# A change to a kernel

A Trainium2 kernel in Tile. Each change is traced through the code before it is run; then its result is given, and at the end why.

## The inputs

From the reference program:

~~~python
D_MODEL = 1024
BATCH = 1
SEQ = 512
DEPTH = 1
DEC_BATCH = 1
DEC_SEQ = 512
PAST_LEN = 128
N_MEM = 256
EPS = 1e-6
S5_WIDTH = D_MODEL // 2
S5_GROUP = 16
S5_GROUPS = S5_WIDTH // S5_GROUP
S5_STATE = 64
DIFF_HEADS = 4
DIFF_DH = D_MODEL // 16
DIFF_VDH = 2 * DIFF_DH
DIFF_QK_WIDTH = 2 * DIFF_HEADS * DIFF_DH
DIFF_WIDTH = DIFF_HEADS * DIFF_VDH
X_HEADS = 4
X_DH = D_MODEL // 8
X_WIDTH = X_HEADS * X_DH
BRANCH_WIDTH = D_MODEL // 2
N_BRANCH = 3
D_FF = -(-8 * D_MODEL // (3 * 256)) * 256
ROPE_THETA = 500000.0
ROPE_DIM = DIFF_DH // 4
Q_BLOCK = 128
IN_SPLITS = (S5_WIDTH,
             S5_WIDTH + DIFF_QK_WIDTH,
             S5_WIDTH + 2 * DIFF_QK_WIDTH,
             S5_WIDTH + 2 * DIFF_QK_WIDTH + DIFF_WIDTH,
             S5_WIDTH + 2 * DIFF_QK_WIDTH + DIFF_WIDTH + X_WIDTH)
IN_COLS = IN_SPLITS[-1] + N_BRANCH * D_MODEL
kernel_name = 'hybrid_s5_diffattn_memory_encoder'
~~~

The reference program's inputs, by name, type and shape:

~~~text
x_prompt: float32 [1, 512, 1024]
x_sample: float32 [1, 512, 1024]
mem_prompt: float32 [1, 256, 1024]
mem_sample: float32 [1, 256, 1024]
norm_mix: float32 [1, 1024]
norm_mem: float32 [1, 1024]
w_in: float32 [1, 1024, 5632]
s5_lambda_re: float32 [1, 2, 32, 64]
s5_lambda_im: float32 [1, 2, 32, 64]
s5_log_step: float32 [1, 2, 32]
s5_b_re: float32 [1, 2, 32, 64, 16]
s5_b_im: float32 [1, 2, 32, 64, 16]
s5_c_re: float32 [1, 2, 32, 16, 64]
s5_c_im: float32 [1, 2, 32, 16, 64]
s5_d: float32 [1, 512]
s5_w_glu: float32 [1, 512, 512]
s5_b_glu: float32 [1, 512]
diff_lambda_q1: float32 [1, 64]
diff_lambda_k1: float32 [1, 64]
diff_lambda_q2: float32 [1, 64]
diff_lambda_k2: float32 [1, 64]
diff_subln: float32 [1, 128]
w_mem_kv: float32 [1, 1024, 1024]
w_up: float32 [1, 3, 512, 1024]
w_out: float32 [1, 1024, 1024]
norm_ffn: float32 [1, 1024]
w_ffn_in: float32 [1, 1024, 5632]
w_ffn_out: float32 [1, 2816, 1024]
norm_final: float32 [1024]
~~~

## The kernel

This version passes the check below. Parts that the changes do not touch are left out, as marked.

~~~python
import math
from contextlib import ExitStack, contextmanager
import numpy as np
import concourse.bass as bass
import concourse.tile as tile
from concourse import mybir
from concourse._compat import with_exitstack
F32 = mybir.dt.float32
F32R = mybir.dt.float32r
I32 = mybir.dt.int32
AF = mybir.ActivationFunctionType
ALU = mybir.AluOpType
AX = mybir.AxisListType
PSUM = bass.MemoryType.PSUM
DRAM = bass.MemoryType.DRAM
P = 128
L = 512
DM = 1024
KD = DM // P
NS = 2
NT = NS * L
EPS = 1e-6
NMEM = 256
FF = 2816
KFF = FF // P
T = 8
NC = L // T
G = 32
VISITS = ((0, 0, 2), (1, 0, 3), (2, 0, 3), (3, 0, 4), (0, 2, 5), (1, 3, 6), (2, 3, 6), (3, 4, 7), (0, 5, 9), (1, 6, 9),
          (2, 6, 9), (3, 7, 9))
NPAIR = 9
NPREP = (16, 28)
NG = (7, 6, 3)
NWARM = 10
SCAN = (33, 40, 47, 53, 60)
ROUND = 12582912.0
# ... lines 37 to 39 left out
    def __init__(self, tc, eng):
        self.tc, self.eng, self.on = tc, eng, False
    def put(self, ins):
        if self.on:
            self.tc.keep_in_program_order(ins)
        return ins
    def matmul(self, *args, **kw):
        return self.put(self.eng.matmul(*args, **kw))
    def transpose(self, *args, **kw):
        return self.put(self.eng.transpose(*args, **kw))
@with_exitstack
def encoder(ctx: ExitStack, tc: tile.TileContext, a, out):
    nc = tc.nc
    V, S, PO, PE = nc.vector, nc.scalar, nc.gpsimd, InOrder(tc, nc.tensor)
    cst = ctx.enter_context(tc.tile_pool(name="cst", bufs=1))
    edge = ctx.enter_context(tc.tile_pool(name="edge", bufs=1, side="right"))
    pad_r = edge.tile([P, 248], F32, name="pad_r")
    V.memset(pad_r, 0.0)
    wp = ctx.enter_context(tc.tile_pool(name="wp", bufs=2))
    rp = ctx.enter_context(tc.tile_pool(name="rp", bufs=2))
    V.memset(rp.tile([P, 184], F32, name="pad_c", bufs=1), 0.0)
    pools = {}
    def open_tags(es, side=None, **tags):
        for tag, n in tags.items():
            pools[tag] = es.enter_context(tc.tile_pool(name=tag, bufs=n, side=side, reuse_waits="tile"))
    def open_banks(**tags):
        bank_es.close()
        for tag, n in tags.items():
            pools[tag] = bank_es.enter_context(tc.tile_pool(name=tag, bufs=n, space=PSUM, reuse_waits="tile"))
# ... lines 69 to 72 left out
    drp = ctx.enter_context(tc.tile_pool(name="drp", bufs=1, space=DRAM))
    def slot(tag, shape=(P, NT), dt=F32, name="sl"):
        return pools[tag].tile(list(shape), dt, tag=tag, name=name)
    def bank(tag="mm"):
        return pools[tag].tile([P, 512], F32, tag=tag, name="bk" + tag)
    def aux():
        return bank("tr")
    ident = cst.tile([P, P], F32, name="ident")
    vec = cst.tile([P, N_VEC], F32, name="vec")
    nc.scalar.dma_start(vec, a["vecs"])
    onec = cst.tile([P, 2], F32, name="onec")
    V.memset(onec, 1.0)
    V.memset(cst.tile([P, 8], F32, name="pad_l"), 0.0)
    epsc = cst.tile([P, 1], F32, name="epsc")
    S.activation(out=epsc, in_=onec[:, 0:1], func=AF.Sqrt)
    S.activation(out=epsc, in_=onec[:, 0:1], func=AF.Copy, scale=EPS)
    def vcol(name, i=0):
        o = VEC[name][0] + i
        return vec[:, o : o + 1]
    def split(hi, lo, src, scale=None):
        if scale is None:
            h = S.copy(hi, src)
            l_ = V.tensor_tensor(out=lo, in0=src, in1=hi.bitcast(F32), op=ALU.subtract)
        else:
            h = S.activation(out=hi, in_=src, func=AF.Copy, scale=scale)
            l_ = V.scalar_tensor_tensor(out=lo, in0=src, scalar=scale, in1=hi.bitcast(F32), op0=ALU.mult, op1=ALU.subtract)
        return h, l_
    last_w = last_s = None
    def weight(src, n=DM, tag=None):
        nonlocal last_w, last_s
        wf = wp.tile([P, DM], F32, tag="wf", name="wf")
        last_w = nc.sync.dma_start(wf[:, :n], src)
        wh, wl = (slot(tag, dt=F32R, name=n_) if tag else wp.tile([P, DM], F32R, tag=n_, name=n_) for n_ in ("wh", "wl"))
        last_s = split(wh[:, :n], wl[:, :n], wf[:, :n])
        return wh, wl
    last_mm = None
    def mm3(outs, wh, wl, xs, k, nk):
        nonlocal last_mm
        ws = slice(k * P, (k + 1) * P)
        for s, (xh, xl) in enumerate(xs):
            PE.matmul(outs[s], wh[:, ws], xh, start=(k == 0), stop=False)
            PE.matmul(outs[s], wh[:, ws], xl, start=False, stop=False)
        for s, (xh, xl) in enumerate(xs):
            last_mm = PE.matmul(outs[s], wl[:, ws], xh, start=False, stop=(k == nk - 1))
    def proj(src, hi, lo, nk=KD, seqs=(0, 1)):
        wh, wl = weight(src, nk * P)
        outs = []
        for s in seqs:
            cs = slice(s * L, (s + 1) * L)
            outs.append(bank())
            for k in range(nk):
                mm3(outs[-1:], wh, wl, [(hi[k][:, cs], lo[k][:, cs])], k, nk)
        return outs
    def sum_sq(acc, x_, first, n=L, eng=PO):
        if first:
            S.square(acc[:, :n], x_)
        else:
            sq = rp.tile([P, L], F32, tag="nsq", name="nsq", bufs=2)
            S.square(sq[:, :n], x_)
            eng.tensor_tensor(out=acc[:, :n], in0=acc[:, :n], in1=sq[:, :n], op=ALU.add)
    def new_acc():
        return rp.tile([P, L], F32, tag="acc", name="acc", bufs=2)
    def rstd(acc, n, nt=4):
        ss = aux()
        for t in range(nt):
            PE.matmul(ss[:, t : t + 1], acc[:, t * P : (t + 1) * P], onec[:, 0:1], start=(t == 0), stop=(t == nt - 1))
        return factor(ss, n, nt)
    def factor(ss, n, nt=4, bias=epsc):
        rs = rp.tile([P, 4], F32, tag="rs", name="rs", bufs=4)
        S.activation(out=rs[:, :nt], in_=ss[:, :nt], func=AF.Sqrt, scale=1.0 / n, bias=bias)
        V.reciprocal(rs[:, :nt], rs[:, :nt])
        bc = aux()
        for t in range(nt):
            PE.transpose(bc[:, t * P : (t + 1) * P], rs[:, t : t + 1].broadcast_to([P, P]), ident)
        return rs, bc
    open_banks(mm=4, tr=4)
    bD = drp.tile([3, 4, P, NT], F32, name="bD")
    gD = drp.tile([24, P, NT], F32, name="gD")
    mD = drp.tile([4, P, 2, L], F32, name="mD")
    yD = drp.tile([512, T, NS, NC], F32, name="yD")
    uD = drp.tile([512, T, NS, NC], F32, name="uD")
# ... lines 154 to 161 left out
    def mem_part(i):
        mt_ = slot("ld", [P, 2, L], name="mt")
        for j in range(2):
            nc.sync.dma_start(mt_[:, j], a["memT"][:, 2 * i + j, :])
            split(mh[i][:, j, :], ml[i][:, j, :], mt_[:, j, :], scale=vcol("norm_mem", 2 * i + j))
    last_sq = None
    def sums(src, tag="wb", ss=None, ts=range(4)):
        nonlocal last_sq
        if ss is None:
            ss = rp.tile([P, 4], F32, tag="ss", name="ss", bufs=3)
        for t in ts:
            tk = slot(tag, [P, DM], name="tk")
            nc.sync.dma_start(tk, src[t])
            last_sq = S.activation(out=tk, in_=tk, func=AF.Square, accum_out=ss[:, t : t + 1])
        return ss
    xt = [slot("su", [P, KD, L], name="xt0"), [slot("wb", [P, 2, L], name="xt1") for _ in range(4)]]
    xt = [[xt[0][:, k] for k in range(KD)], [xt[1][k // 2][:, k % 2] for k in range(KD)], xt[0], xt[1]]
    def x_load(s, ts=range(4)):
        for i in ts:
            nc.sync.dma_start(xt[2][:, 2 * i : 2 * i + 2] if s == 0 else xt[3][i], a["xT"][s, :, 2 * i : 2 * i + 2, :])
    def x_norm(s, bc, ks):
        cs = slice(s * L, (s + 1) * L)
        for k in ks:
            x_ = xt[s][k]
            V.scalar_tensor_tensor(out=x_, in0=x_, scalar=vcol("norm_mix", k), in1=bc, op0=ALU.mult, op1=ALU.mult)
            S.copy(xh[k][:, cs], x_)
            V.tensor_tensor(out=xl[k][:, cs], in0=x_, in1=xh[k].bitcast(F32)[:, cs], op=ALU.subtract)
# ... lines 189 to 208 left out
    def mem_v(c, w):
        wh, wl = w
        if c == 0:
            ob.extend(bank() for _ in range(4))
        for im in [(i,) for i in range(4)] if c == 3 else [range(4)]:
            for n, (x_, w_) in enumerate(((mhk, wh), (mlk, wh), (mhk, wl))):
                for kt in (2 * c, 2 * c + 1):
                    wsl = slice((kt % 2) * L, (kt % 2) * L + L)
                    for i in im:
                        PE.matmul(ob[i], x_[kt][:, i * P : (i + 1) * P], w_[:, wsl], start=(kt == 0 and n == 0),
                                  stop=(kt == KD - 1 and n == 2))
    def queued():
        return tc.issue_after(last_w.ins)
    @contextmanager
    def yielding(sp):
        with tc.issue_after(sp[0].ins), tc.issue_after(sp[1].ins):
            yield
# ... lines 226 to 228 left out
    wf = wp.tile([P, DM], F32, tag="wf", name="wf")
    wh, wl = (wp.tile([P, DM], F32R, tag=n_, name=n_) for n_ in ("wh", "wl"))
# ... lines 231 to 249 left out
    norm = []
    mem_k(2, mw[2], lambda: norm.append(factor(ss0, DM)[1]))
    mw.append(weight(a["w_mv"][0]))
    with queued():
# ... lines 254 to 295 left out
    def x_of(k, s):
        return xh[k][:, s * L : (s + 1) * L], xl[k][:, s * L : (s + 1) * L]
# ... lines 298 to 310 left out
    def behind():
        return tc.issue_after(last_mm.ins)
    def gates(n):
        for _ in range(n):
            t = next(todo)
            o = proj(a["w_in"][20 + t], xh, xl)
            gt = slot("ld", name="gt")
            for s in range(NS):
                cs = slice(s * L, (s + 1) * L)
                S.activation(out=gt[:, cs], in_=o[s], func=AF.Tanh, scale=0.5)
            nc.sync.dma_start(gD[t], gt)
    next(s5)
# ... lines 323 to 336 left out
    rpp = res_.enter_context(tc.tile_pool(name="rope", bufs=1, side="right", reuse_waits="tile"))
    rope = []
    for nm in ("c", "s"):
        r_ = rpp.tile([P, L], F32, tag=f"r{nm}", name=f"r{nm}")
# ... lines 341 to 344 left out
    wD = {(m, p): drp.tile([P, n, 2, P], F32, name=f"wD{m}_{p}") for m, p, n in pieces if n}
    def raw_in(raw, m, p, whole=True):
        f = slice(2 * p * P, (2 * p + 2) * P)
        nc.sync.dma_start(raw[:, 1:3], a["w_fo"][m, :, f].rearrange("p (a n) -> p a n", n=P))
        if whole:
            return nc.sync.dma_start(raw[:, 0::3], a["w_fo"][m + 4, :, f].rearrange("p (a n) -> p a n", n=P))
        f = slice((2 * p + 1) * P, (2 * p + 2) * P)
        return nc.sync.dma_start(raw[:, 3], a["w_fo"][m + 4, :, f])
    def raw_sums(raw):
        a21, a11, a12, a22 = (raw[:, i] for i in range(4))
        PO.tensor_tensor(out=a22, in0=a21, in1=a22, op=ALU.add)
        PO.tensor_tensor(out=a21, in0=a11, in1=a21, op=ALU.subtract)
        PO.tensor_tensor(out=a11, in0=a22, in1=a11, op=ALU.subtract)
        return PO.tensor_tensor(out=a12, in0=a12, in1=a11, op=ALU.subtract)
    def prepare(es_, todo_):
        pq = es_.enter_context(tc.tile_pool(name="pq", bufs=1, side="right", reuse_waits="tile"))
        raws = []
        def load():
            if len(raws) < len(todo_):
                raws.append(pq.tile([P, 4, P], F32, tag="raw", name="raw", bufs=4))
                with queued():
                    raw_in(raws[-1], *todo_[len(raws) - 1][:2])
        def part(n_, j, w_):
            m, p, _ = todo_[n_]
            k = w_.shape[1]
            hl = pq.tile([P, k, 2, P], F32R, tag=f"hl{k}", name="hl", bufs=k // 2)
            split(hl[:, :, 0], hl[:, :, 1], w_, scale=0.5)
            nc.sync.dma_start(wD[m, p][:, j : j + k], hl.bitcast(F32))
        for _ in range(3):
            load()
        yield
        for n_, (m, p, k) in enumerate(todo_):
            load()
            if k == 7:
                part(n_, 4, raws[n_][:, 1:4])
            if k == 7 or n_ == 0:
                raw_sums(raws[n_])
                yield
            part(n_, 0, raws[n_])
            if n_ + 1 < len(todo_) and todo_[n_ + 1][2] == 4:
                raw_sums(raws[n_ + 1])
            yield
    def half_piece(behind_=()):
        with ExitStack() as es_:
            for i_ in behind_:
                es_.enter_context(tc.issue_after(i_.ins))
            return next(prep, None)
# ... lines 392 to 395 left out
    for t in range(4):
# ... lines 397 to 402 left out
        V.tensor_tensor(out=ut, in0=ut, in1=yt, op=ALU.mult)
        S.activation(out=ut, in_=ut, func=AF.Tanh, scale=math.sqrt(2.0 / math.pi))
        V.scalar_tensor_tensor(out=yt, in0=ut, scalar=1.0, in1=yt, op0=ALU.add, op1=ALU.mult)
        for s in range(NS):
            split(*(z_[t][:, s * L : (s + 1) * L].rearrange("p (j c) -> p j c", j=T) for z_ in (zh, zl)), yt[:, :, s, :], scale=0.5)
        zs.append(yt)
    gates(NG[2])
    with behind():
        mrs = cst.tile([P, 4], F32, name="mrs")
# ... lines 412 to 415 left out
    bh = rp.tile([P, 4], F32, tag="bh", name="bh")
    V.tensor_scalar_mul(bh, vec[:, VEC["s5_b_glu"][0] : VEC["s5_b_glu"][0] + 4], 0.5)
    for t in range(4):
        o = proj(a["w_glu"][t], zh, zl, 4)
        sg = slot("zt", name="sg")
        for s in range(NS):
            S.activation(out=sg[:, s * L : (s + 1) * L], in_=o[s], func=AF.Tanh, scale=0.5, bias=bh[:, t : t + 1])
        for s in range(NS):
            g_ = sg[:, s * L : (s + 1) * L].rearrange("p (j c) -> p j c", j=T)
# ... lines 425 to 428 left out
    def softmax_parts(pool, col, sc, n, scale, nm, sums=None, bufs=2):
        nonlocal last_x
        nb = col.tile([P, 1], F32, tag=nm + "nb", name="nb")
        V.tensor_reduce(out=nb, in_=sc, axis=AX.X, op=ALU.max, negate=True)
        if scale != 1.0:
            V.tensor_scalar_mul(nb, nb, scale)
        e = pool.tile([P, n], F32, tag=nm + "e", name="e", bufs=bufs)
        sm = col.tile([P, 1], F32, tag=nm + "s", name="sm") if sums is None else sums
        last_x = S.activation(out=e, in_=sc, func=AF.Exp, bias=nb, scale=scale, accum_out=sm)
        if sums is not None:
            return e, sm
        r = col.tile([P, 1], F32, tag=nm + "r", name="r")
# ... lines 441 to 445 left out
    g04 = cst.tile([P, 1], F32, name="g04")
    V.tensor_scalar_mul(g04, vcol("diff_subln"), 0.5 * (1.0 - LAMBDA_INIT))
    mkh, mkl, mvh, mvl = [], [], [], []
    def memory(i):
# ... lines 450 to 452 left out
        if i < 2:
            V.tensor_tensor(out=mt_, in0=mt_, in1=mbc.unsqueeze(1).broadcast_to([P, 2, L]), op=ALU.mult)
            split(th, tl, mt_)
        else:
            for j in range(2):
                split(th[:, j], tl[:, j], mt_[:, j], scale=mrs[:, 2 * i - 4 + j : 2 * i - 3 + j])
        if i < 2:
            mkh.extend(th[:, j] for j in range(2))
# ... lines 461 to 466 left out
    open_banks(mm=2, sc=3, tr=2, oo=1)
    open_tags(phase, xT=4)
    xa = phase.enter_context(tc.tile_pool(name="xa", bufs=2, reuse_waits="tile"))
    xcol = phase.enter_context(tc.tile_pool(name="xcol", bufs=2, reuse_waits="tile"))
    pes = ExitStack()
    prep = prepare(pes, pieces[: NPREP[0]])
    next(prep)
    queue = []
    owed = 0
    def fill(n):
        nonlocal owed
        owed += n
        while owed > 0 and queue:
            r = next(queue[0], None)
            if r is None:
                queue.pop(0)
            else:
                owed -= r
        if not queue:
            owed = 0
    def finish(g):
        while any(g is g_ for g_ in queue):
            fill(1)
    def units(src, hi, lo, use, nk=KD):
        wh, wl = weight(src, nk * P)
        for s in range(NS):
            cs = slice(s * L, (s + 1) * L)
            o = bank()
            for k in range(nk):
                mm3([o], wh, wl, [(hi[k][:, cs], lo[k][:, cs])], k, nk)
                if k == nk - 1:
                    use(s, o)
                if k % 2 == 1:
                    yield 6
    def gate_units():
        t = next(todo)
        gt = slot("ld", name="gt")
        def use(s, o):
            S.activation(out=gt[:, s * L : (s + 1) * L], in_=o, func=AF.Tanh, scale=0.5)
        yield from units(a["w_in"][20 + t], xh, xl, use)
        nc.sync.dma_start(gD[t], gt)
    def v_units(hf, res):
        ws = [weight(a["w_v"][hf, c]) for c in range(2)]
        for s in range(NS):
            vh, vl = (slot("v2" if hf == 1 and s == 0 else "v", [P, 4, 256], F32R, n_) for n_ in ("vh", "vl"))
            for i2 in range(2):
                ob = bank()
                for kt in range(KD):
                    wh, wl = ws[kt // 4]
                    wsl = slice(kt % 4 * 256, kt % 4 * 256 + 256)
                    for i in range(2):
                        dst = ob[:, i * 256 : i * 256 + 256]
                        tk = slice(s * L + (2 * i2 + i) * P, s * L + (2 * i2 + i + 1) * P)
                        PE.matmul(dst, xh[kt][:, tk], wh[:, wsl], start=(kt == 0 and i == 0), stop=False)
                        PE.matmul(dst, xh[kt][:, tk], wl[:, wsl], start=False, stop=False)
                        PE.matmul(dst, xl[kt][:, tk], wh[:, wsl], start=False, stop=(kt == KD - 1 and i == 1))
                    if kt == KD - 1:
                        split(*(v_[:, 2 * i2 : 2 * i2 + 2, :].rearrange("p t n -> p (t n)") for v_ in (vh, vl)), ob)
                    if kt % 2 == 1:
                        yield 6
            res.append((vh, vl))
    qs, qs_in = {}, []
    def xq_units(h):
        def use(s, o):
            qs[h, s] = tuple(xa.tile([P, L], F32R, tag=n_, name=n_, bufs=3) for n_ in ("qh", "ql"))
            qs_in[:] = split(*qs[h, s], o)
        return units(a["w_in"][16 + h], xh, xl, use)
    v0, v1, dq0 = [], [], {}
    for _ in xq_units(0):
# ... lines 536 to 539 left out
    lp = phase.enter_context(tc.tile_pool(name="lam", bufs=1, reuse_waits="tile"))
    lv = lp.tile([P, 4, 64], F32, tag="lv", name="lv", bufs=1)
    nc.sync.dma_start(lv, a["lamv"])
    V.tensor_tensor(out=lv[:, 0:2, :], in0=lv[:, 0:2, :], in1=lv[:, 2:4, :], op=ALU.mult)
    ld = lp.tile([P, 2], F32, tag="ld", name="ld", bufs=1)
    V.tensor_reduce(out=ld, in_=lv[:, 0:2, :], axis=AX.X, op=ALU.add)
    le = exp_small(nc, lp, ld, 2)
    nlam = cst.tile([P, 1], F32, name="nlam")
    V.tensor_scalar(out=nlam, in0=le[:, 1:2], scalar1=1.0, scalar2=-LAMBDA_INIT, op0=ALU.mult, op1=ALU.add)
    V.tensor_tensor(out=nlam, in0=nlam, in1=le[:, 0:1], op=ALU.subtract)
    xq = {h: xq_units(h) for h in range(1, 4)}
    queue += [xq[1], gate_units(), xq[2], xq[3], v_units(0, v0), gate_units(), units(a["w_in"][4], xh, xl, dq0.__setitem__)]
    PE.on = True
    steps = [(h, s, lt) for h in range(4) for s in range(NS) for lt in range(4)]
    es, pT = {}, {}
    AHEAD = 2
    for i in range(-AHEAD, len(steps) + 1):
        if i + AHEAD < len(steps):
            h, s, lt = steps[i + AHEAD]
            if h and s == lt == 0:
                finish(xq[h])
            ms = slice(s * NMEM, (s + 1) * NMEM)
            qh, ql = (q_[:, lt * P : (lt + 1) * P] for q_ in qs[h, s])
            sc = bank("sc")
            PE.matmul(sc[:, :NMEM], qh, mkh[h][:, ms], start=True, stop=False)
            PE.matmul(sc[:, :NMEM], qh, mkl[h][:, ms], start=False, stop=False)
            PE.matmul(sc[:, :NMEM], ql, mkh[h][:, ms], start=False, stop=True)
            e, r = softmax_parts(xa, xcol, sc[:, :NMEM], NMEM, P ** -0.5, "x", bufs=3)
            last_e = last_x, V.tensor_scalar_mul(e, e, r)
            es[i + AHEAD] = e
        fill(9 if i == 0 else 5)
        if 0 <= i < len(steps):
            h, s, lt = steps[i]
            if lt == 0:
                pT[h, s] = tuple(slot("xT", [P, 2, L], F32R, n_) for n_ in ("xpTh", "xpTl"))
            e = es.pop(i)
            tr = aux()
            for j in range(2):
                PE.transpose(tr[:, j * P : (j + 1) * P], e[:, j * P : (j + 1) * P], ident)
            split(*(p_[:, :, lt * P : (lt + 1) * P] for p_ in pT[h, s]), tr[:, : 2 * P].rearrange("p (j q) -> p j q", j=2))
        fill(5 if i < len(steps) else 15)
        if i > 0 and steps[i - 1][2] == 3:
            h, s, _ = steps[i - 1]
            pTh, pTl = pT.pop((h, s))
            oo = bank("oo")
            hs = slice(h * P, (h + 1) * P)
            for j in range(2):
                PE.matmul(oo, mvh[s][:, j, hs], pTh[:, j, :], start=(j == 0), stop=False)
                PE.matmul(oo, mvh[s][:, j, hs], pTl[:, j, :], start=False, stop=False)
                PE.matmul(oo, mvl[s][:, j, hs], pTh[:, j, :], start=False, stop=(j == 1))
            osb = xa.tile([P, L], F32, tag="osb", name="xosb", bufs=1)
            S.copy(osb, oo)
            nc.sync.dma_start(bD[2, h, :, s * L : (s + 1) * L], osb)
        half_piece(last_e)
    while queue:
        fill(6)
    assert next(prep, None) is None
    pes.close()
    phase.close()
    open_banks(mm=2, sc=2, tr=1, oo=1)
    open_tags(phase, v2=2, qk=12, pL=3, pH=1)
    aes = ExitStack()
    ap_ = aes.enter_context(tc.tile_pool(name="att", bufs=2, reuse_waits="tile"))
    acol = aes.enter_context(tc.tile_pool(name="acol", bufs=2, reuse_waits="tile"))
    mask = [(i + 8) if i < 8 else (i - 8 if i < 16 else i) for i in range(32)]
    MAPS = (slice(0, 64), slice(64, P))
    turned, turn_no = [], 0
    def settle(upto=None):
        while turned and (upto is None or turned[0][0] <= upto):
            turned.pop(0)[1]()
    def rotated(is_q):
        hl = tuple(slot("qk", [P, NT], F32R, n_) for n_ in ("rh", "rl"))
        def use(s, o):
            settle()
            hi, lo = (t_[:, s * L : (s + 1) * L] for t_ in hl)
            t1 = ap_.tile([P, L], F32, tag="t1", name="t1", bufs=1)
            V.tensor_tensor(out=t1, in0=o, in1=rope[0], op=ALU.mult)
            t2 = ap_.tile([P, L], F32, tag="t2", name="t2", bufs=1)
            V.stream_shuffle(t2, o, mask)
            PO.tensor_tensor(out=t2, in0=t2, in1=rope[1], op=ALU.mult)
            PO.tensor_tensor(out=t1, in0=t1, in1=t2, op=ALU.add)
            turned.append((turn_no, lambda: split(hi, lo, t1, scale=0.125 if is_q else None)))
        return hl, use
    qk = {}
    def qk_units(h, is_q):
        qk[h, is_q], use = rotated(is_q)
        yield from units(a["w_in"][(4 if is_q else 8) + h], xh, xl, use)
    mg = [None] * KD
    mgh, mgl = [None] * KD, [None] * KD
    def merge_load(n, t):
        yt = slot("ld", name="yt")
        nc.sync.dma_start(yt, bD[n, t])
        return yt
    def merge_split(b, n, t, tag, yt):
        h_, l_ = (slot(tag, [P, NT], F32R, f"{n_}{t}") for n_ in ("yh", "yl"))
        split(h_, l_, yt, scale=(0.125, None, 0.5)[n])
        b[0][t], b[1][t] = h_, l_
    def merge_units(n, b, m, first=False, last=False):
        gt = slot("ld", name="gl")
        nc.sync.dma_start(gt, gD[n * KD + m])
        if first:
            mg[m] = slot("mg", name=f"mg{m}")
        def use(s, o):
            cs = slice(s * L, (s + 1) * L)
            dst = mg[m] if first else gt
            V.scalar_tensor_tensor(out=dst[:, cs], in0=gt[:, cs], scalar=1.0, in1=o, op0=ALU.add, op1=ALU.mult)
        yield from units(a["w_up"][n, m], *b, use, 4)
        if not first:
            PO.tensor_tensor(out=mg[m], in0=mg[m], in1=gt, op=ALU.add)
        if last:
            mgh[m] = slot("ms", [P, NT], F32R, f"mgh{m}")
            mgl[m] = slot("ms", [P, NT], F32R, f"mgl{m}")
            split(mgh[m], mgl[m], mg[m])
    mes, zes = ExitStack(), ExitStack()
    b0, b1, b2 = (([None] * 4, [None] * 4) for _ in range(3))
    b2_in = []
    b1_in = []
    def merges():
        res_.close()
        xp_es.close()
        open_tags(mes, side="right", mg=8, y=8)
        for m in range(KD):
            yield from merge_units(0, b0, m, first=True)
            if 3 <= m < 7:
                with tc.issue_after(last_s[0].ins):
                    merge_split(b2, 2, m - 3, "y", b2_in[m - 3])
            if 2 <= m < 6:
                b2_in.append(merge_load(2, m - 2))
        for m in range(KD):
            yield from merge_units(2, b2, m)
            if m == 2:
                open_tags(zes, side="right", z=4)
            if m in (2, 3):
                merge_split(b1, 1, m - 2, "z", merge_load(1, m - 2))
            elif m in (4, 5):
                b1_in.append(merge_load(1, m - 2))
    qk[0, True], use = rotated(True)
    for s in range(NS):
        use(s, dq0[s])
    for g_ in (qk_units(0, False), qk_units(1, True)):
        for _ in g_:
            pass
    dk = {h: qk_units(h, False) for h in range(1, 4)}
    v1_ = v_units(1, v1)
    queue += [gate_units(), dk[1], qk_units(2, True), gate_units(), dk[2], v1_, qk_units(3, True), gate_units(), dk[3],
              gate_units(), merges()]
    s0, ss, osb = {}, {}, {}
    pl, ods = {}, {}
    eD = drp.tile([16, 4, 4, 32, 2 * P], F32, name="eD")
    def scores(i):
        nonlocal last_e
        h, s, qt = steps[i]
        cs = slice(s * L, (s + 1) * L)
        if h and s == qt == 0:
            finish(dk[h])
        if s == qt == 0:
            settle()
        if qt == 0:
            s0[h, s] = acol.tile([P, 4], F32, tag="s0", name="s0", bufs=3)
        (qh, ql), (kh, kl) = qk[h, True], qk[h, False]
        sc = [pools["sc"].tile([P, 2, L], F32, tag="sc", name="bksc") for _ in range(2)]
        for t in range(2):
            qs_ = slice(s * L + (qt + t) * P, s * L + (qt + t + 1) * P)
            for q_, k_ in ((qh, kh), (qh, kl), (ql, kh)):
                for mp, rows in enumerate(MAPS):
                    PE.matmul(sc[t][:, mp], q_[rows, qs_], k_[rows, cs], start=(k_ is kh and q_ is qh), stop=(q_ is ql))
        eT = ap_.tile([P, 4, 4, 2, 32], F32, tag="eT", name="eT", bufs=1)
        for t in range(2):
            nb = acol.tile([P, 2], F32, tag="dnb", name="nb")
            V.tensor_reduce(out=nb, in_=sc[t], axis=AX.X, op=ALU.max, negate=True)
            e0, e1 = (ap_.tile([P, L], F32, tag=f"d{mp}e", name="e", bufs=2 - mp) for mp in range(2))
            sm0, sm1 = s0[h, s][:, qt + t : qt + t + 1], acol.tile([P, 1], F32, tag="ds", name="sm")
            S.activation(out=e0, in_=sc[t][:, 0], func=AF.Exp, bias=nb[:, 0:1], accum_out=sm0)
            last_x = S.activation(out=e1, in_=sc[t][:, 1], func=AF.Exp, bias=nb[:, 1:2], accum_out=sm1)
            r1 = acol.tile([P, 1], F32, tag="dr", name="r")
            V.reciprocal(r1, sm1)
            V.scalar_tensor_tensor(out=r1, in0=r1, scalar=nlam, in1=sm0, op0=ALU.mult, op1=ALU.mult)
            V.scalar_tensor_tensor(out=e0, in0=e1, scalar=r1, in1=e0, op0=ALU.mult, op1=ALU.add)
# ... lines 718 to 723 left out
    def turn(u):
        lo, hi = pl[u], slot("pH", [P, 4, 2 * P], F32R, "pH")
        split(hi, lo, lo.bitcast(F32))
        pT[u] = tuple(t_.rearrange("p g (j n) -> p j g n", j=4) for t_ in (hi, lo))
    def outputs(u):
        h, s, qt = steps[2 * u]
        if h == 2 and s == 0:
            finish(v1_)
        vh, vl = (v1 if h >= 2 else v0)[s]
        vs = slice((h % 2) * P, (h % 2) * P + P)
        pH, pL = pT.pop(u)
        if qt == 0:
            ods[h, s] = bank("oo")
            osb[h, s] = rp.tile([P, L], F32, tag="nsq", name="osb", bufs=2)
        cs = slice(qt * P, (qt + 2) * P)
        od = ods[h, s][:, cs]
        for j in range(4):
            PE.matmul(od, vh[:, j, vs], pH[:, j, :], start=(j == qt == 0), stop=False)
            PE.matmul(od, vh[:, j, vs], pL[:, j, :], start=False, stop=False)
            PE.matmul(od, vl[:, j, vs], pH[:, j, :], start=False, stop=(j == 3 and qt == 2))
        if qt == 2:
            for a_ in range(2):
# ... lines 746 to 748 left out
    def squares(i):
        h, s, _ = steps[i]
        tr = aux()
        ss[h, s] = rp.tile([P, 4], F32, tag="ss", name="ss", bufs=3)
        for t in range(4):
            PE.transpose(tr[:, t * P : (t + 1) * P], osb[h, s][:, t * P : (t + 1) * P], ident)
        sq = new_acc()
        for t in range(4):
            S.activation(out=sq[:, t * P : (t + 1) * P], in_=tr[:, t * P : (t + 1) * P], func=AF.Square,
                         accum_out=ss[h, s][:, t : t + 1])
        V.scalar_tensor_tensor(out=s0[h, s], in0=s0[h, s], scalar=EPS * P, in1=s0[h, s], op0=ALU.mult, op1=ALU.mult)
        V.tensor_tensor(out=ss[h, s], in0=ss[h, s], in1=s0[h, s], op=ALU.add)
    def normed(i):
        h, s, _ = steps[i]
        _, bc = factor(ss[h, s], P, bias=0.0)
        V.scalar_tensor_tensor(out=osb[h, s], in0=osb[h, s], scalar=g04, in1=bc, op0=ALU.mult, op1=ALU.mult)
        nc.sync.dma_start(bD[1, h, :, s * L : (s + 1) * L], osb[h, s])
    n, first = len(steps), {}
    for i in range(-1, n + 4):
        if i % 2 and i + 1 < n:
            scores(i + 1)
        fill(10 if i < n - 1 else 16)
        settle(turn_no - 2)
        turn_no += 1
        fill(10)
        settle(turn_no - 2)
        turn_no += 1
        if i % 2 and 2 < i <= n + 1:
            outputs(i // 2 - 1)
        if i % 2 == 0 and 1 < i <= n:
            turn(i // 2 - 1)
        if 2 < i <= n + 2 and steps[i - 3][2] == 3:
            squares(i - 3)
        if i > 3 and steps[i - 4][2] == 3:
            normed(i - 4)
        if i in (17, 19, 21, 23):
            t = (0, 1, 3, 2)[(i - 17) // 2]
            with yielding(last_e):
                merge_split(b0, 0, t, "v" if t == 3 else "qk", first[t])
        if i in (15, 17, 19, 21):
            t = (0, 1, 3, 2)[(i - 15) // 2]
            first[t] = merge_load(0, t)
    aes.close()
    while queue:
        fill(24)
    assert next(todo, None) is None
    PE.on = False
    phase.close()
    ves.close()
    open_banks(mm=6, tr=2)
# ... lines 799 to 803 left out
    for m in range(KD):
        for _ in merge_units(1, b1, m, last=True):
            pass
    zes.close()
# ... lines 808 to 812 left out
    aps = aes.enter_context(tc.tile_pool(name="ffs", bufs=1, side="right", reuse_waits="tile"))
    ses = ExitStack()
    open_tags(ses, side="right", x1=4, xr=2, ts=1)
    x1D = drp.tile([KD, P, NT], F32, name="x1D")
    x1 = {}
    accs = [new_acc() for _ in range(NS)]
    def out_tile(m, s, w):
        cs = slice(s * L, (s + 1) * L)
        xr = slot("xr", [P, L], name="xr")
        nc.sync.dma_start(xr, a["xT"][s, :, m, :])
        ps = bank()
        for k in range(KD):
            mm3([ps], w[0], w[1], [(mgh[k][:, cs], mgl[k][:, cs])], k, KD)
        V.tensor_tensor(out=x1[m][:, cs], in0=ps, in1=xr, op=ALU.add)
        nc.sync.dma_start(x1D[m, :, cs], x1[m][:, cs])
        sum_sq(accs[s], x1[m][:, cs], m == 0)
    last_p = None
    def quad_sums(xa_, xb_, tag="ts", third=PO):
        nonlocal last_p
        b11, b12, b21, b22 = xa_[:, 0:L], xa_[:, L:NT], xb_[:, 0:L], xb_[:, L:NT]
        t_ = slot(tag, [P, 4, L], name="ts")
        V.tensor_tensor(out=t_[:, 0], in0=b12, in1=b11, op=ALU.subtract)
        last_p = third.tensor_tensor(out=t_[:, 2], in0=b22, in1=b12, op=ALU.subtract)
        V.tensor_tensor(out=t_[:, 1], in0=b22, in1=t_[:, 0], op=ALU.subtract)
        V.tensor_tensor(out=t_[:, 3], in0=b21, in1=t_[:, 1], op=ALU.subtract)
        return t_
    def quad_room(i):
        j = i // 2 % 2
        return slot(f"th{j}", [P, 7, L], F32R, "th"), slot(f"tl{j}", [P, 7, L], F32R, "tl")
    last_q = None
    def quad_split(i, xa_, xb_, t_):
        nonlocal last_q
        th, tl = quad_room(i)
        split(th[:, 0], tl[:, 0], xa_[:, 0:L])
        split(th[:, 1:3].rearrange("p a n -> p (a n)"), tl[:, 1:3].rearrange("p a n -> p (a n)"), xb_)
        split(th[:, 3:5], tl[:, 3:5], t_[:, 0:2])
        last_q = split(th[:, 5:7], tl[:, 5:7], t_[:, 2:4])
        return th, tl
    def operands(i, third=PO):
        xa_, xb_ = x1[i], x1[i + 4]
        S.activation(out=xa_, in_=xa_, func=AF.Copy, scale=vcol("norm_ffn", i))
        V.tensor_scalar_mul(xb_, xb_, vcol("norm_ffn", i + 4))
        return quad_split(i, xa_, xb_, quad_sums(xa_, xb_, third=third))
    H = 4 * P
    last_ws = None
    def weights4(i):
        nonlocal last_w, last_ws
        a1, a2 = (wp.tile([P, DM], F32, tag="wf", name="wf") for _ in range(2))
# ... lines 861 to 863 left out
        def sp(pool, src, sfx, *names):
            n = len(names) * H
            nonlocal last_s
            wh, wl = (pool.tile([P, DM], F32R, tag=t_ + sfx, name=t_, bufs=2) for t_ in ("wh", "wl"))
            last_s = split(wh[:, :n], wl[:, :n], src)
            for j, nm in enumerate(names):
                res[nm] = (wh[:, j * H : (j + 1) * H], wl[:, j * H : (j + 1) * H])
# ... lines 871 to 904 left out
    last_d = PO.tensor_copy(rp.tile([P, 4], F32, tag="rs", name="mark", bufs=4)[:, :1], ops[-1][1].bitcast(F32)[:, 6, L - 1 :])
    ses.close()
    ap2 = phase.enter_context(tc.tile_pool(name="ffn", bufs=1, reuse_waits="tile"))
    fes = ExitStack()
    aD = [drp.tile([P, NT], F32, name=f"aD{i}") for i in range(KFF)]
    def product(ps, w, o, ks=range(4)):
        wh, wl = w
        for k in ks:
            th, tl = ops[k]
            ws_ = slice(k * P, (k + 1) * P)
            PE.matmul(ps, wh[:, ws_], th[:, o], start=(k == 0), stop=False)
            PE.matmul(ps, wh[:, ws_], tl[:, o], start=False, stop=False)
            PE.matmul(ps, wl[:, ws_], th[:, o], start=False, stop=(k == 3))
    SEVEN = (("A11", 0), ("S2", 4), ("A12", 1), ("S3", 5), ("S1", 3), ("A22", 6), ("S4", 2))
# ... lines 919 to 941 left out
    def summed(tag, p_, other, bufs=1):
        nonlocal last_sum
        t_ = (rp if tag == "nsq" else ap2).tile([P, L], F32, tag=tag, name=tag, bufs=bufs)
        last_sum = V.tensor_tensor(out=t_, in0=p_, in1=other, op=ALU.add)
        return t_
    def quadrants(ps, p0, other=("up", "gf")):
        nonlocal last_c
        p1 = ap2.tile([P, L], F32, tag="p1", name="p1")
        last_c = S.copy(p1, p0)
        u2 = summed("u2", next(ps), p1)
        c11 = summed("gf", next(ps), p1, 2)
        u3 = summed("u3", next(ps), u2)
        p5 = next(ps)
        u4 = summed("p1", p5, u2)
        c22 = summed("up", p5, u3, 2)
        c21 = summed(other[0], next(ps), u3, 2)
        return c11, summed(other[1], next(ps), u4, 2), c21, c22
    def act_pair(p, tag="ts", third=PO):
        xa_, xb_ = slot("ld", name="fa"), slot("ld", name="fb")
        nc.sync.dma_start(xa_, aD[2 * p])
        nc.sync.dma_start(xb_, aD[2 * p + 1])
        return xa_, xb_, quad_sums(xa_, xb_, tag, third)
    def all7(i):
        wg = weights4(i)
        with yielding(last_q):
            w = next(wg)
        with tc.issue_after(last_p.ins if i > 1 else last_d.ins):
            for _ in wg:
                pass
        return w
    nxt_w, last_t = res0, None
    for i in range(KFF):
        w = nxt_w or all7(i)
        nxt_w = None
        if i == 4:
            prep = prepare(pes, pieces[NPREP[0] : NPREP[1]])
            next(prep)
        elif i == KFF - 3:
            assert next(prep, None) is None
            pes.close()
            open_tags(fes, side="right", tsa=1, tsb=1)
        if i == KFF - 1:
            with tc.issue_after(last_s[1].ins):
                acts = [act_pair(0, "tsa"), act_pair(1, "tsb", V)]
            PE.on = True
        ps = products(i, w)
        p0 = next(ps)
# ... lines 989 to 993 left out
        ac = ap2.tile([P, NT], F32, tag="ac", name="ac")
        def activate(s, gf, up):
            nonlocal last_t
            cs = slice(s * L, (s + 1) * L)
            V.tensor_tensor(out=gf, in0=gf, in1=accs[s], op=ALU.mult)
            last_t = S.activation(out=ac[:, cs], in_=gf, func=AF.Tanh, scale=0.5)
            PO.tensor_tensor(out=up, in0=up, in1=accs[s], op=ALU.mult)
            V.scalar_tensor_tensor(out=ac[:, cs], in0=ac[:, cs], scalar=1.0, in1=gf, op0=ALU.add, op1=ALU.mult)
            V.tensor_tensor(out=ac[:, cs], in0=ac[:, cs], in1=up, op=ALU.mult)
# ... lines 1003 to 1023 left out
    def pair_in():
        pairs.append(quad_split(len(pairs), *act_pair(len(pairs))))
    nb = KFF - 2 * NPAIR
    kept, lasts = [], []
    def last_rows(m):
        return a["w_fo"][m, :, 2 * NPAIR * P :]
    def keep(n):
        if not kept:
            lasts.extend(quad_room(NPAIR + 1))
        for _ in range(n):
            i = len(kept)
            if i % 2 == 0:
                lasts[2:] = [slot("ld", [P, 2, L], name="fw")]
            k0, k1, raw = lasts
            with queued():
                nc.sync.dma_start(raw[:, i % 2], last_rows(i))
            kept.append((k0[:, i - 1], k1[:, i - 1], raw[:, i % 2]) if i else raw[:, 0])
    n_w, last_7, last_h, last_r = 0, None, None, None
    def w_room(n):
        nonlocal n_w
        n_w += 1
        tag = ("wf", "wf", "wh", "wl", "wh", "wl")[n_w % 6]
        return wp.tile([P, DM], F32R, tag=tag, name="w7")[:, : n * 2 * P].rearrange("p (j h c) -> p j h c", h=2, c=P)
    def weights7(i, m, p, n):
        nonlocal last_w, last_7, last_h, last_r
        raw = None
        if n < 7:
            raw = (slot("ld", [P, L], name="fr") if n == 0 and i % 2 and i < len(pieces) - 2 else new_acc()).rearrange(
                "p (a n) -> p a n", n=P)
            last_w = raw_in(raw, m, p, n == 0)
# ... lines 1054 to 1078 left out
    n_p, held = 0, []
# ... lines 1080 to 1151 left out
    PE.on = False
    def ones(ss, sq, n, start=False, stop=False):
        for t in range(n // P):
            PE.matmul(ss[:, t : t + 1], sq[:, t * P : (t + 1) * P], onec[:, 0:1], start=(start and t == 0),
                      stop=(stop and t == n // P - 1))
    def column_sums(acc, n):
        ss = aux()
        ones(ss, acc, n, True, True)
        return ss
    def scaled(m, c0, n):
        S.activation(out=y[m][:, c0 : c0 + n], in_=y[m][:, c0 : c0 + n], func=AF.Copy, scale=vcol("norm_final", m))
# ... lines 1163 to 1189 left out
    for c, n in ((0, L), (L, L // 2), (L + L // 2, L // 2)):
        acc = new_acc()
        for m in range(KD):
            if c == 0:
                if m == 0:
                    wh, wl = (wp.tile([P, DM], F32R, tag=n_, name=n_) for n_ in ("wh", "wl"))
# ... lines 1196 to 1215 left out
            sq = rp.tile([P, L], F32, tag="nsq", name="nsq", bufs=2)
# ... lines 1217 to 1230 left out
LAMBDA_INIT = 0.8 - 0.6 * math.exp(-0.3 * 0)
VEC = {}
N_VEC = 0
# ... lines 1234 to 1237 left out
def exp_small(nc, pool, x, n):
    V = nc.vector
    def tl(nm):
        return pool.tile([P, n], F32, tag=f"ex{n}{nm}", name="ex" + nm, bufs=1)
# ... lines 1242 to 1256 left out
def s5_gen(k):
    tc, nc, a, slot, aux, drp, ident = k.tc, k.nc, k.a, k.slot, k.aux, k.drp, k.ident
    V, S, PO, PE = nc.vector, nc.scalar, nc.gpsimd, nc.tensor
    st, pre, rt = ExitStack(), ExitStack(), ExitStack()
    k.open_tags(st, su=1)
    sp = st.enter_context(tc.tile_pool(name="s5", bufs=1, reuse_waits="tile"))
    cp = rt.enter_context(tc.tile_pool(name="s5c", bufs=1, side="right", reuse_waits="tile"))
    V.memset(cp.tile([P, 64], F32, name="pad_s"), 0.0)
    k.open_tags(rt, side="right", it=3, wb=6)
    k.open_tags(pre, mem=5)
    pp = pre.enter_context(tc.tile_pool(name="s5p", bufs=1, reuse_waits="tile"))
    yield
    lr, li, ls = (pp.tile([P, G], F32, tag="m_" + n_, name=n_) for n_ in ("lr", "li", "ls"))
# ... lines 1270 to 1272 left out
    def sm(nm, n=G):
        return pp.tile([P, n], F32, tag="m_" + nm, name=nm)
# ... lines 1275 to 1279 left out
    E = sm("E")
# ... lines 1281 to 1309 left out
    pr = pp.tile([P, 9, G], F32, name="pr")
    pi = pp.tile([P, 9, G], F32, name="pi")
# ... lines 1312 to 1316 left out
    V.scalar_tensor_tensor(out=pi[:, 1, :], in0=E, scalar=1.0, in1=sn, op0=ALU.add, op1=ALU.mult)
    def cmul(eng, outr, outi, ar, ai, br, bi, t1, t2):
        eng.tensor_tensor(out=t1, in0=ar, in1=br, op=ALU.mult)
        eng.tensor_tensor(out=t2, in0=ai, in1=bi, op=ALU.mult)
        eng.tensor_tensor(out=outr, in0=t1, in1=t2, op=ALU.subtract)
        eng.tensor_tensor(out=t1, in0=ar, in1=bi, op=ALU.mult)
        eng.tensor_tensor(out=t2, in0=ai, in1=br, op=ALU.mult)
        eng.tensor_tensor(out=outi, in0=t1, in1=t2, op=ALU.add)
    ta, tb = (pp.tile([P, 512], F32, name=n_) for n_ in ("ta", "tb"))
# ... lines 1326 to 1343 left out
    br, bi = pp.tile([P, G, 16], F32, name="br"), pp.tile([P, G, 16], F32, name="bi")
    cr, cn = cp.tile([P, G, 16], F32, name="cr"), cp.tile([P, G, 16], F32, name="cn")
# ... lines 1346 to 1351 left out
    b_r, b_i = cp.tile([P, G, 16], F32, name="b_r"), cp.tile([P, G, 16], F32, name="b_i")
# ... lines 1353 to 1355 left out
    qr, qi = cp.tile([P, 8, G], F32, name="qr"), cp.tile([P, 8, G], F32, name="qi")
    xr_, xi_ = cp.tile([P, 8, G], F32, name="xr_"), cp.tile([P, 8, G], F32, name="xi_")
# ... lines 1358 to 1362 left out
    l8r = sp.tile([P, 2, G, NS], F32, name="l8r")
    l8i = sp.tile([P, 2, G, NS], F32, name="l8i")
# ... lines 1365 to 1370 left out
    def by_group(v, o):
        return v[:, 8 * o : 8 * o + 8, :].unsqueeze(2).broadcast_to(sh4)
    def by_token(v, o):
        return v[:, :, 8 * o : 8 * o + 8].rearrange("p e g -> p g e").unsqueeze(3).broadcast_to(sh4)
    def cprod(tag, ar, ai, xr, xi, sub):
        tiles = [slot(tag, [P, 8, 8 if sub else 9, 16], name=n_) for n_ in ("cxr", "cxi")]
        for o_, x1, x2, op in ((tiles[0], ar, ai, ALU.subtract if sub else ALU.add), (tiles[1], ai, ar, ALU.add if sub else ALU.subtract)):
            o_ = o_[:, :, 0:8, :]
            t1 = slot(tag, sh4, name="ct1")
            V.tensor_tensor(out=t1, in0=x1, in1=xr, op=ALU.mult)
            V.tensor_tensor(out=o_, in0=x2, in1=xi, op=ALU.mult)
            V.tensor_tensor(out=o_, in0=t1, in1=o_, op=op)
        return tiles
    def input_weights(o):
        res = []
        for w_ in cprod("it", by_group(b_r, o), by_group(b_i, o), by_token(qr, o), by_token(qi, o), True):
            w_ = w_.rearrange("p g e h -> p (g e h)")
            t_ = slot("wb", [P, 8 * P], name="wb")
            for g4 in range(2):
                tr = aux()
                for g in range(4):
                    PE.transpose(tr[:, g * P : (g + 1) * P], w_[:, (4 * g4 + g) * P : (4 * g4 + g + 1) * P], ident)
                S.copy(t_[:, g4 * 512 : g4 * 512 + 512], tr)
            res.append(t_)
        return res
    wbs = [input_weights(o) for o in range(3)]
    yield
    gD = drp.tile([G, 16, 15, 16], F32, name="gD5")
    cD = drp.tile([4, 2, P, 8, 144], F32, name="cD")
    l48 = cp.tile([P, 2, 8, 48], F32, name="l48")
    PO.memset(l48, 0.0)
    V.memset(cp.tile([P, 160], F32, name="pad_s"), 0.0)
    def output_weights(o):
# ... lines 1404 to 1422 left out
        for g4, kp in enumerate(kps):
            gk = cp.tile([112, 2, 144], F32, tag="gk", name="gk", bufs=2)
# ... lines 1425 to 1439 left out
    ss = st.enter_context(tc.tile_pool(name="s5s", bufs=1, reuse_waits="tile"))
    st_t = ss.tile([P, 2, G, NS, NC], F32, name="st")
# ... lines 1442 to 1460 left out
    for i in range(2, NC):
        p_ = sp.tile([P, 2, G * NS], F32, tag="p_", name="p_")
        q_ = sp.tile([P, 2, G * NS], F32, tag="q_", name="q_")
# ... lines 1464 to 1473 left out
    def kernels_in(o):
        w_ = slot("ow", [P, 8, P], name="w_")
        gv = gD[8 * o : 8 * o + 8].rearrange("g h t q -> h g (t q)")
        for j in range(8):
            nc.sync.dma_start(w_[j * 16 : (j + 1) * 16], gv[:, :, (7 - j) * 16 : (7 - j) * 16 + 128])
        return w_
    def c_in(o):
        c_r, c_n = (slot("oc", [P, 8, 144], name=n_) for n_ in ("c_r", "c_n"))
        nc.sync.dma_start(c_r, cD[o, 0])
        nc.sync.dma_start(c_n, cD[o, 1])
        return c_r, c_n
# ... lines 1485 to 1515 left out
def _tok(x):
    return x.reshape(NC, T, *x.shape[1:]).swapaxes(0, 1).reshape(L, *x.shape[1:])
def _mtiles(w):
    K, M = w.shape
    return np.ascontiguousarray(w.reshape(K // P, P, M // P, P).transpose(2, 1, 0, 3)).reshape(M // P, P, K)
def _moving(w, kc):
    K, N = w.shape
    return np.ascontiguousarray(w.reshape(K // (P * kc), kc, P, N).transpose(0, 2, 1, 3)).reshape(K // (P * kc), P, kc * N)
def _cols(v):
    return v.reshape(-1, P).T
def _rope():
    inv = (1.0 / (500000.0 ** (np.arange(0, 16, 2, dtype=np.float64) / 16.0))).astype(np.float32)
    ang = (np.arange(L, dtype=np.float32)[:, None] * inv[None, :]).astype(np.float64)
    cos, sin = _tok(np.cos(ang)), _tok(np.sin(ang))
    c, s = np.ones((P, L)), np.zeros((P, L))
    for b in (0, 64):
        c[b : b + 8], c[b + 8 : b + 16] = cos.T, cos.T
        s[b : b + 8], s[b + 8 : b + 16] = -sin.T, sin.T
    c, s = c.astype(np.float32), s.astype(np.float32)
    return {"rope_c": c, "rope_s": s}
# ... lines 1536 to 1574 left out
def unlayout(o):
    y = o.transpose(0, 3, 2, 1).reshape(NS, T, NC, DM).swapaxes(1, 2).reshape(NS, 1, L, DM)
    return np.ascontiguousarray(y[0]), np.ascontiguousarray(y[1])
def kernel(**inputs):
    import concourse.bacc as bacc
    from concourse.bass_utils import run_bass_kernel_spmd
    arrays = {"in_" + k_: v_ for k_, v_ in layout(inputs).items()}
    nc = bacc.Bacc("TRN2", target_bir_lowering=False, num_devices=1, dynamic_dma_scratch_size=1024)
    a = {k_[3:]: nc.dram_tensor(k_, v_.shape, F32, kind="ExternalInput").ap() for k_, v_ in arrays.items()}
    out = nc.dram_tensor("out_y", (NS, P, KD, L), F32, kind="ExternalOutput").ap()
    with tile.TileContext(nc, schedule_with_timeline_sim=True) as tc:
        encoder(tc, a, out)
    r = run_bass_kernel_spmd(nc, [arrays], core_ids=[0])
    return unlayout(r.results[0]["out_y"])
~~~

## The check

Each version is built for the chip and then run in the instruction-level simulator with its race detector on. The run must end, and the outputs must be finite and agree with the reference within bounds. A version can fail by a data race, a semaphore race, a deadlock, NaN or inf, wrong values, a read of memory that it has not written, or a refusal by the build. The simulator fills memory that was never written with NaN and refuses most reads of bytes that still belong to an earlier tile. Tile gives a tile its slot at its first write; tiles of one tag take their slots in the order in which the code first writes them, while other ready work may be reordered; a deadlock over slots is found when the kernel is built.

## Change 1, to the kernel above

~~~diff
--- before.py
+++ after.py
@@ -604,10 +604,10 @@
     mask = [(i + 8) if i < 8 else (i - 8 if i < 16 else i) for i in range(32)]
     MAPS = (slice(0, 64), slice(64, P))
     turned, turn_no = [], 0
-    def settle(upto=None):
-        while turned and (upto is None or turned[0][0] <= upto):
-            turned.pop(0)[1]()
-    def rotated(is_q):
+    def settle(upto=None, head=4):
+        while turned and (turned[0][0] <= upto if upto is not None else any(t_[1] <= head for t_ in turned)):
+            turned.pop(0)[2]()
+    def rotated(h, is_q):
         hl = tuple(slot("qk", [P, NT], F32R, n_) for n_ in ("rh", "rl"))
         def use(s, o):
             settle()
@@ -618,11 +618,11 @@
             V.stream_shuffle(t2, o, mask)
             PO.tensor_tensor(out=t2, in0=t2, in1=rope[1], op=ALU.mult)
             PO.tensor_tensor(out=t1, in0=t1, in1=t2, op=ALU.add)
-            turned.append((turn_no, lambda: split(hi, lo, t1, scale=0.125 if is_q else None)))
+            turned.append((turn_no, h, lambda: split(hi, lo, t1, scale=0.125 if is_q else None)))
         return hl, use
     qk = {}
     def qk_units(h, is_q):
-        qk[h, is_q], use = rotated(is_q)
+        qk[h, is_q], use = rotated(h, is_q)
         yield from units(a["w_in"][(4 if is_q else 8) + h], xh, xl, use)
     mg = [None] * KD
     mgh, mgl = [None] * KD, [None] * KD
@@ -673,7 +673,7 @@
                 merge_split(b1, 1, m - 2, "z", merge_load(1, m - 2))
             elif m in (4, 5):
                 b1_in.append(merge_load(1, m - 2))
-    qk[0, True], use = rotated(True)
+    qk[0, True], use = rotated(0, True)
     for s in range(NS):
         use(s, dq0[s])
     for g_ in (qk_units(0, False), qk_units(1, True)):
@@ -681,7 +681,7 @@
             pass
     dk = {h: qk_units(h, False) for h in range(1, 4)}
     v1_ = v_units(1, v1)
-    queue += [gate_units(), dk[1], qk_units(2, True), gate_units(), dk[2], v1_, qk_units(3, True), gate_units(), dk[3],
+    queue += [dk[1], gate_units(), qk_units(2, True), v1_, dk[2], qk_units(3, True), gate_units(), dk[3], gate_units(),
               gate_units(), merges()]
     s0, ss, osb = {}, {}, {}
     pl, ods = {}, {}
@@ -693,7 +693,7 @@
         if h and s == qt == 0:
             finish(dk[h])
         if s == qt == 0:
-            settle()
+            settle(head=h)
         if qt == 0:
             s0[h, s] = acol.tile([P, 4], F32, tag="s0", name="s0", bufs=3)
         (qh, ql), (kh, kl) = qk[h, True], qk[h, False]
~~~

### Trace

1. The diff, hunk by hunk.
   - `settle` gains `head=4`. With `upto` absent it pops while any entry has a head number at or below `head`, and it calls element 2 of the entry.
   - `rotated` gains `h`.
   - `turned` entries become `(turn_no, h, lambda)`. They concern tag `qk` (12 slots) and `t1` (bufs=1).
   - `qk_units` and the direct call `rotated(0, True)` pass `h`.
   - `queue` is reordered. Old: gate, dk1, q2, gate, dk2, v1_, q3, gate, dk3, gate, merges. New: dk1, gate, q2, v1_, dk2, q3, gate, dk3, gate, gate, merges. Tags touched include `ld`, `qk`, `v`, `v2` and PSUM `mm` (2 banks).
   - `scores` calls `settle(head=h)`.

2. Can `settle` leave a needed split undone, or lose `t1`? `use` calls `settle()` with `head=4`. Every head is 0 to 3, so `any(...)` holds until the list is empty. Every pending split is therefore traced before the single `t1` gets its next tile, and `turned` holds at most one entry. Before `scores(0)` the k0 and q1 generators have run; each `use` flushed its predecessor, so only q1 s=1 (head 1) remains. `settle(head=0)` leaves it, and `scores(0)` reads only `qk[0, ...]`. The lambda binds `hi`, `lo`, `t1` per call, and no name in it changed. `settle(turn_no - 2)` compares element 0 and calls element 2. This closes.

3. Is q1 or k1 written before `scores(8)` reads it? That call is made at i=7, after `finish(dk[1])` and `settle(head=1)`, which flushes any entry with head 1. For h=2 and h=3 the same two calls precede the reads. This closes.

4. Does the queue keep its number of gates, so that `assert next(todo, None) is None` still holds? Old: gates at positions 1, 4, 8, 10, four in all. New: positions 2, 7, 9, 10, four in all. Closed by the count.

5. Pace of the queue. `units` yields 6 at each odd k: 4 yields x 2 sequences x 6 = 48. `v_units` yields 6 at each odd kt: 2 s x 2 i2 x 4 x 6 = 96, of which 48 per s. The main loop does `fill(10)` twice per trip from i=-1, so 20*(i+2) is owed by the end of trip i.
   - Old: gate 48, dk1 96, q2 144, gate 192, dk2 240, v1_ s=0 to 288, s=1 to 336.
   - New: dk1 48, gate 96, q2 144, v1_ s=0 to 192, s=1 to 240, dk2 to 288.
   `finish(dk[2])`, in `scores(16)` at i=15, comes after 320 owed by i=14, so it finds dk2 already done at 288. It speeds up nothing before it.

6. When does v1_ first write its s=1 tiles? `slot("v2" if hf == 1 and s == 0 else "v", ...)` gives s=0 the two `v2` slots; s=1 takes two tiles of `v`. The first write is the `split` at kt=7 of i2=0, run by the 4th `next` of s=1.
   - New order: that is `next` number 36 (progress 216). At i=9 the first fill reaches 210 owed, which is 35 calls; the second fill (220) runs call 36. The write is traced at i=9.
   - Old order: call 52 (progress 312). At i=14 the first fill owes 310; 51 calls give 306, so call 52 runs at i=14.

7. When are the `v0` tiles finished with? `vh, vl = (v1 if h >= 2 else v0)[s]`, so `v0[0]` is read for h=0, s=0 and h=1, s=0. The latter are steps 8 to 11, u=4 and u=5. `outputs(i // 2 - 1)` runs on odd i, so u=4 is at i=11 and u=5 at i=13. `v0[1]` is read until u=7, at i=17. The old write at i=14 falls just after the last reader of `v0[0]`; the new write at i=9 falls before it.

8. How many `v` slots exist? The `open_tags` line for `v` is left out. `v0` holds four `v` tiles at once (two sequences, hi and lo). The separate `v2=2`, opened only when `phase` reopens and used only for v1's s=0, serves a purpose when `v` has four slots and all are still held. The later `v` user, `merge_split(b0, 0, 3, "v", ...)` at i=21, comes after `v0[1]` ends at i=17, which also fits four. With four, the s=1 tiles must take the slots of `v0[0]`, which free only after the u=5 matmuls.

9. Does a late slot merely stall, or close a cycle? `PE.on = True` was set earlier and `keep_in_program_order` fixes the order of matmuls as traced. `ob = bank()` uses `mm`, opened with `mm=2`.
   - s=1, i2=0 fills one `mm` bank (i=9). Its `split` writes `vh`, `vl` and cannot start, since the slot is held.
   - s=1, i2=1 fills the second `mm` bank (calls 37 to 40, done at 240, end of i=10). Its `split` writes the same two tiles and cannot start either.
   - dk2 begins at the first `fill` of i=11. Its `o = bank()` needs an `mm` bank, and both are held by unread v1_ results.
   - The u=4 matmuls come at the end of i=11, and the u=5 matmuls, the last readers of `v0[0]`, at i=13. Both stand behind dk2's first matmul in TensorE's fixed order.
   So dk2's matmul waits for a bank, the bank for a split, the split for a `v` slot, the slot for the u=5 matmuls, and those for dk2's matmul. The body of `outputs` shown reads `vh` and `vl` on PE, and its omitted lines cannot move those reads earlier. The Trainium skill's page on TensorE says MATMULs start and complete in program order, so the hardware queue offers no way round.

10. Could `qk` supply a separate fault? q0, k0, q1, k1, q2, k2 fill its 12 slots. q3 begins at progress 288, and head 0 is last read by `scores(6)` at i=5. The `qk` merges at i=17, 19 and 23 come after `scores(14)` at i=13 ends head 1, and `scores(22)` at i=21 ends head 2. No cycle there.

11. Weighing. The head-limited settling closes at `finish(dk[h])` followed by `settle(head=h)`. The queue reorder moves the `v` write from i=14 to i=9, ahead of the readers at i=11 and i=13, with only two `mm` banks as slack. The cycle of step 9 does not depend on timing, and it should be met while slots are assigned, before any value is computed. The one unseen premise is the `v` count, which the use of `v2` supports. The forecast is a deadlock found at build.

Verdict before the run: it deadlocks (chance of passing: 5 in 100).

### Result

The version deadlocked.

~~~text
DeadlockException: Deadlock detected!
Tile vh_5962 (needed by I-6061, InstTensorCopy from kernel.py::94) is waiting for a slot of tag 'v' of pool 'v' (bufs=4); all of that tag's slots are held by vh_4409, vh_4666, vl_4410, vl_4667.
Tile bkmm_6198 (needed by I-6199, InstMatmult from kernel.py::47) is waiting for a slot of tag 'mm' of pool 'mm' (bufs=2); all of that tag's slots are held by bkmm_5964, bkmm_6063.
Tile wf_6805 (needed by I-6806, InstDMACopy from kernel.py::104) is waiting for a slot of tag 'wf' (without tag= or offset=, a tile's tag is its name) of pool 'wp' (bufs=2); all of that tag's slots are held by wf_6485, wf_6642.
Tile wh_6487 (needed by I-6489, InstTensorCopy from kernel.py::94) is waiting for a slot of tag 'wh' (without tag= or offset=, a tile's tag is its name) of pool 'wp' (bufs=2); all of that tag's slots are held by wh_6194, wh_6338.
Tile pH_6274 (needed by I-6275, InstTensorCopy from kernel.py::94) is waiting for a slot of tag 'pH' (without tag= or offset=, a tile's tag is its name) of pool 'pH' (bufs=1); all of that tag's slots are held by pH_6128.
If the tiles on a line above must be live at the same time, raise bufs= for their tag or give some of them another tag.
  line 1585, in kernel: with tile.TileContext(nc, schedule_with_timeline_sim=True) as tc:
~~~

## Trying a fix

Step 9 found this cycle: `vh_5962` waits for one of the four `v` slots (bufs=4, all held by `v0`), and `bkmm_6198`, dk2's bank, waits behind `bkmm_5964` and `bkmm_6063`. Moving `v1_` behind dk2 and q3 restores its start at 240.

~~~diff
--- before.py
+++ after.py
@@ -682,5 +682,5 @@
     dk = {h: qk_units(h, False) for h in range(1, 4)}
     v1_ = v_units(1, v1)
-    queue += [dk[1], gate_units(), qk_units(2, True), v1_, dk[2], qk_units(3, True), gate_units(), dk[3], gate_units(),
+    queue += [dk[1], gate_units(), qk_units(2, True), dk[2], qk_units(3, True), v1_, gate_units(), dk[3], gate_units(),
               gate_units(), merges()]
     s0, ss, osb = {}, {}, {}
~~~

`v1_` spans 240 to 336, so its first `v` write is traced at progress 312, at i=14, after the u=5 matmuls of i=13. Placing it behind dk2 alone would start q3's bank at i=13, too early. q3 now starts at i=8, after head 0's last scores at i=5, so `qk` has room. Four gates remain. The unseen `ld` count and the earlier dk3 are the remaining risk, and a small one. Chance of passing: 88 in 100.

The patched version passed the check.

The run confirms the reordered queue in the simulator, without a run on a chip. The patch cures the fault for the check: `v1_` no longer fills both banks with results that wait for the slots of `v0[0]` before the last reader of `v0[0]` is traced. It gives up only the early place of `v1_`; the head-limited `settle` and the other queue moves stay. A gate and `dk[2]` ahead of `v1_` would also start it at 240, by count; no run tested that.

## Why change 1 failed

The rule comes from the code and the message: where the last readers of a slot run on the ordered engine, they must be traced before whatever on that engine waits, directly or through a bank, for that slot. With `PE.on = True`, TensorE keeps its traced order, so a matmul that waits for a bank holds back every later one, those that would free the slot included. Before the change, two gates, `dk[1]`, `qk_units(2, True)` and `dk[2]` stood ahead of `v1_` and put its first `v` write at i=14, behind the last reader of `v0[0]`.

On a chip. The build stops while the instructions are being ordered, so no program exists and nothing reaches a chip.

The trace in hindsight. Step 9 decided the case, on the counts of steps 5 to 7. The message shows its links of bank, split and `v` slot, while the u=5 matmuls come from the code alone. Step 8 inferred the size of `v` from its uses, as its `open_tags` line is left out; `bufs=4` settles it. The head-limited `settle` of steps 2 and 3 stays in the patched version, which passed, and that supports closing it there. The run showed no second fault.

To carry over. When queued work is reordered around an engine kept in program order, recompute the trip at which each moved item first writes a tile, and compare it with the trip of the last reader of the slot it must take. Then check whether the result banks run out before that reader is traced.
